# A change to a kernel

A Trainium2 kernel in raw Bass. Each change is traced through the code before it is run; then its result is given, and at the end why.

## The inputs

From the reference program:

~~~python
D_MODEL = 2048
BATCH = 1
SEQ = 128
DEPTH = 1
DEC_BATCH = 1
DEC_SEQ = 256
PAST_LEN = 128
GRID_W = 64
D_MIX = D_MODEL
GLA_WIDTH = D_MIX // 2
GLA_HEADS = 4
GLA_DV = GLA_WIDTH // GLA_HEADS
GLA_DK = GLA_DV // 2
GLA_KDIM = GLA_HEADS * GLA_DK
GLA_RANK = 16
GLA_TAU = 16.0
GLA_CHUNK = 64
HY_WIDTH = D_MIX - GLA_WIDTH
HY_ORDER = 2
HY_SHORT = 3
HY_BANDS = 16
HY_PE_DIM = 1 + 2 * HY_BANDS
HY_FILTER_HIDDEN = 64
HY_TARGET = 1e-2
HY_FAST_PCT = 0.3
HY_SLOW_PCT = 1.5
N_GROUPS = 4
EXP_PER_GROUP = 4
N_EXPERTS = N_GROUPS * EXP_PER_GROUP
TOP_K_IN_GROUP = 2
D_EXPERT = D_MODEL // 4
N_IN_COLS = 2 * GLA_KDIM + 2 * GLA_WIDTH + 2 * GLA_RANK + (HY_ORDER + 1) * HY_WIDTH
EPS = 1e-6
kernel_name = 'hybrid_gla_hyena_hmoe_diffusion_step'
~~~

The reference program's inputs, by name, type and shape:

~~~text
x_prompt: float32 [1, 128, 2048]
x_sample: float32 [1, 256, 2048]
c: float32 [1, 2048]
state_gla_fwd: float32 [1, 1, 4, 128, 256]
state_gla_bwd: float32 [1, 1, 4, 128, 256]
c_ctx: float32 [2048]
w_ada: float32 [1, 2048, 12288]
b_ada: float32 [1, 12288]
g_pre_mix: float32 [1, 2048]
g_post_mix: float32 [1, 2048]
g_pre_ffn: float32 [1, 2048]
g_post_ffn: float32 [1, 2048]
w_in: float32 [1, 2048, 6176]
w_dec_f: float32 [1, 16, 512]
b_dec_f: float32 [1, 512]
w_dec_b: float32 [1, 16, 512]
b_dec_b: float32 [1, 512]
g_gla: float32 [1, 256]
hy_conv_w: float32 [1, 3, 3072]
hy_conv_b: float32 [1, 3072]
hy_w1: float32 [1, 33, 64]
hy_b1: float32 [1, 64]
hy_w2: float32 [1, 64, 64]
hy_b2: float32 [1, 64]
hy_w3: float32 [1, 64, 4096]
hy_freq: float32 [1, 64]
hy_bias: float32 [1, 2, 1024]
g_hy: float32 [1, 1024]
w_out: float32 [1, 2048, 2048]
w_router_grp: float32 [1, 2048, 4]
b_router_grp: float32 [1, 4]
w_router_exp: float32 [1, 2048, 16]
b_router_exp: float32 [1, 16]
w_exp_gate: float32 [1, 16, 2048, 512]
w_exp_up: float32 [1, 16, 2048, 512]
w_exp_down: float32 [1, 16, 512, 2048]
~~~

## The kernel

This version passes the check below. Parts that the changes do not touch are left out, as marked.

~~~python
import math
from contextlib import ExitStack
import numpy as np
import concourse.bass as bass
from concourse import mybir
F32 = mybir.dt.float32
I32 = mybir.dt.int32
ALU = mybir.AluOpType
ACT = mybir.ActivationFunctionType
AX = mybir.AxisListType
P = 128
D = 2048
KT = D // P
SEQ, DEC = 128, 256
NT = (SEQ + DEC) // P
TOK = NT * P
COND = [0, 1, 1]
HEADS, DK, DV, CHUNK = 4, 128, 256, 64
NCH = TOK // CHUNK
# ... lines 20 to 23 left out
BANDS, HID = 16, 64
PE_DIM = 1 + 2 * BANDS
NG, EPG = 4, 4
NE = NG * EPG
DE = 512
EPS = 1e-6
NCOL = 512
COL_Q, COL_K, COL_V, COL_G = 0, 512, 1024, 2048
COL_LR, COL_HY = 3072, 3104
SLOT = 4096
RING = 3
BLK = 64
MAXB = NE + (2 * TOK - 2) // BLK
Y_ROWS = NE * BLK + 3 * DEC
NO_ROW = 4096
MAGIC = 1.5 * 2.0 ** 23
TWO_PI_HI = 6.28125
TWO_PI_LO = 2 * math.pi - TWO_PI_HI
PI_SAFE = 3.1415925
TILES = [[0], [1, 2]]
NROW = 6
COS, SIN, COS_ODD, SIN_ODD, BACK = 0, 1, 2, 3, 4
NTAB = 10
def shape_constants():
    ident = np.eye(P, dtype=np.float32)
    tri = np.triu(np.ones((P, P), np.float32), 1)
    sel = np.zeros((P, 2, P), np.float32)
    for j in range(4):
        for c in range(2):
            sel[32 * j + c, c] = 1
    total = np.zeros((P, 32), np.float32)
    for j in range(4):
        total[32 * j + np.arange(NG + NE), np.arange(NG + NE)] = 1
# ... lines 57 to 64 stand in the diff
    masks[:, 0] = same & (i[:, None] <= i[None, :])
    masks[:, 1] = same & (i[:, None] >= i[None, :])
    w = (i + 0.5) * np.pi / P
    even, odd = np.outer(i, w), np.outer(i + 0.5, w)
    ahead = [np.cos(even), np.sin(even), np.cos(odd), np.sin(odd)]
    back = [m.T / n for m, n in zip(ahead[:2] + ahead, (P, P, 2 * P, 2 * P, 2 * P, 2 * P))]
    dft = np.stack(ahead + back, 1)
    pe, decay = np.zeros((PE_DIM, TOK), np.float32), np.zeros((P, NT, HYW), np.float32)
    bands = np.linspace(1e-4, BANDS - 1, BANDS, dtype=np.float32).astype(np.float64)
    rate = np.abs(np.linspace(math.log(1e-2) / 1.5, math.log(1e-2) / 0.3, HYW, dtype=np.float32))
    for tiles in TILES:
        n = P * len(tiles)
        for a, t in enumerate(tiles):
            taps = (len(tiles) * i + a).astype(np.float64)
            ang = (2 * np.pi * taps / n)[:, None] * bands
            t01 = taps / (n - 1)
            pe[:, t * P:(t + 1) * P] = np.concatenate([t01[:, None], np.cos(ang), -np.sin(ang)], 1).T
            decay[:, t] = np.exp(-t01[:, None] * rate.astype(np.float64))
    return dict(k_base=base, k_masks=masks, k_dft=dft.astype(np.float32).reshape(P, -1), k_pe=pe, k_decay=decay)
N_ROWS = BLK + MAXB + 2 + TOK // BLK + MAXB + 1
class Engine:
    def __init__(self, eng, step_sem):
        self.e, self.step, self.n, self.last = eng, step_sem, {}, None
    def op(self, ins, sem=None):
        sem = self.step if sem is None else sem
        ins.then_inc(sem, 1)
        self.n[sem.name] = self.n.get(sem.name, 0) + 1
        self.last = (sem, self.n[sem.name])
    def sync(self):
        self.e.wait_ge(*self.last)
# ... lines 95 to 99 left out
AT_GAIN = AT_MOD + 6 * NCOL
# ... lines 101 to 103 left out
def build(nc, T):
    ctx = ExitStack()
    with ctx:
        def sb(name, shape, dt=F32):
            return ctx.enter_context(nc.sbuf_tensor("s_" + name, shape, dt))
        sems = {}
        def S(name):
            if name not in sems:
                sems[name] = ctx.enter_context(nc.semaphore(name))
            return sems[name]
        mem = sb("mem", [P, MEM])
        ring_mem = mem[:, 0:AT_ARENA]
        arena = mem[:, AT_ARENA:AT_HT]
# ... lines 117 to 123 stand in the diff
        attm = sb("attm", [P, 2, 2, P])
        sT = sb("sT", [P, KT, 32])
        modT = sb("modT", [P, 2, 2, KT])
        colA = sb("colA", [P, 50])
        colB = sb("colB", [P, 96])
        hdn = sb("hdn", [P, TOK])
        stat = sb("stat", [P, 64])
        decs = sb("decs", [P, 2, HEADS, NCH])
        one_col = sb("one_col", [P, 2, 32])
        slot_i = sb("slot_i", [P, 2, NT], I32)
        wpair = sb("wpair", [P, 2, NT])
# ... lines 135 to 140 stand in the diff
        sel = base[:, 2 * P:4 * P].rearrange("p (c m) -> p c m", c=2)
        total = base[:, 4 * P:4 * P + 32]
        at_row = 4 * P + 32
        pos_row = base[:, at_row:at_row + BLK]
        blk_row = base[:, at_row + BLK:at_row + BLK + MAXB + 2]
# ... lines 146 to 151 stand in the diff
            assert start + n <= ARENA, (start, n)
            v = arena[0:rows, start:start + n]
            if len(shape) == 1:
                return v
            names = "abcde"[:len(shape)]
            sizes = dict(zip(names, shape))
# ... lines 158 to 161 left out
        w1s = region(24576, HID, rows=PE_DIM)
        w2s = region(24640, 2 * HID, rows=HID)
        pe_sb = region(24768, TOK, rows=PE_DIM)
        ftmp = region(23552, 2, TOK)
        rowsA = region(25856, P, rows=50)
        rowsB = region(25984, P, rows=96)
# ... lines 168 to 193 left out
        def at(start, *shape, rows=P):
            v = mem[0:rows, start:start + int(np.prod(shape))]
# ... lines 196 to 198 left out
        br = mem[:, AT_GAIN + 512:AT_GAIN + 512 + NG + NE]
        rt_at = [AT_GAIN + 544]
        rT = region(23040, TOK)
        def small(*shape):
            v = at(rt_at[0], *shape)
            rt_at[0] += int(np.prod(shape))
            assert rt_at[0] <= MEM
            return v
        r_log, r_ex, r_grp = small(NT, NG + NE), small(2, NT, 4), small(NT, 4)
        r_t4, r_pri, r_oh = small(NT, 4), small(NT, 4), small(2, NT, 4)
        r_top, r_t1, r_pg, r_m2 = small(NT), small(NT), small(NT), small(NT)
        r_one, r_pair, r_slot = small(2, NT, NE), small(NT, NE), small(NT, NE)
# ... lines 211 to 216 stand in the diff
        def weights(e, j):
            i = (LOADS_A_EXPERT * e + j) % len(MOE_SLOTS)
            return mem[:, MOE_SLOTS[i]:MOE_SLOTS[i] + SLOT].rearrange("p (k n) -> p k n", k=8 if j < 4 else 2)
        hgT = at(43008, KT, BLK)
        heT = at(43008 + KT * BLK, 4, BLK)
        hg = at(AT_MOD, D, rows=BLK)
        he = at(AT_MOD + D, DE, rows=BLK)
        sg = at(AT_GAIN + 512, DE, rows=BLK)
        ysl = at(AT_GAIN + 1024, 2, NCOL)
        yga_at = [MOE_SLOTS[i] + o for i in (6, 7, 8) for o in (0, D)]
# ... lines 227 to 232 stand in the diff
        uses, used = {}, {b: [] for b in range(8)}
        def nth_read(reader, key):
            names = used[uses[key][0]]
            return sum(reader in uses[k][1] for k in names[:uses[key][2]])
        def wait_read(eng, reader, key):
            eng.wait_ge(S(f"free_{reader}{uses[key][0]}"), nth_read(reader, key))
        def take(pe, bank, key, readers=("dve",)):
            assert key not in uses, key
            if used[bank]:
                for r in uses[used[bank][-1]][1]:
                    wait_read(pe, r, used[bank][-1])
            uses[key] = (bank, readers, len(used[bank]) + 1)
            used[bank].append(key)
        def filled(key):
            return S(f"full{uses[key][0]}")
        def read(eng, key):
            bank, _, nth = uses[key]
            eng.wait_ge(S(f"full{bank}"), nth)
            return bank
        def freed(reader, key):
            return S(f"free_{reader}{uses[key][0]}")
# ... lines 254 to 256 left out
        def next_slot(pe, src):
            i = len(loads)
            slot = i % RING if i < KT else (i - KT + 1) % 2
            nth = 1 + sum(n == slot for n, _ in loads)
# ... lines 261 to 263 left out
        def slot_done(ins, key=None):
            if key is None:
                n = 1 + sum(s is S("ring_used") for s, _ in released)
                ins.then_inc(S("ring_used"), 1)
                released.append((S("ring_used"), n))
            else:
                ins.then_inc(filled(key), 1)
                released.append((filled(key), uses[key][2]))
# ... lines 272 to 280 left out
        CHUNKS, PIECES = 16, 4
# ... lines 282 to 289 left out
        def piece_src(n):
            q, a, b = chunk_place(n // PIECES)
            rows = n % PIECES * 4 * P
# ... lines 293 to 303 left out
        def wait_chunk_summed(eng, m):
            if m in CLOSING:
                bank, _, nth = uses[chunk_key(m)]
# ... lines 307 to 316 left out
        def _(pe):
            mm, tr = nc.tensor.matmul, nc.tensor.transpose
# ... lines 319 to 321 left out
            tr(ps[:, 5, 0:50], rowsA, ident[0:50, 0:50]).then_inc(filled("colA"), 1)
            pe.wait_ge(S("in_rowsB"), 32)
            take(pe, 4, "colB")
            tr(ps[:, 4, 0:96], rowsB, ident[0:96, 0:96]).then_inc(filled("colB"), 1)
            pe.wait_ge(S("in_mlp"), 16 * 9)
            take(pe, 3, "hid1")
            mm(ps[0:HID, 3, 0:TOK], w1s, pe_sb, start=True, stop=True).then_inc(filled("hid1"), 1)
            def ada_sum(m):
# ... lines 330 to 340 left out
                mi.then_inc(filled(key) if m in CLOSING else S("chunk_summed"), 1)
            ada_at = [0]
            def ada_step():
# ... lines 344 to 346 left out
                for n in range(8):
# ... lines 348 to 353 left out
                    if k == KT - 1 and n == 3:
                        m.then_inc(filled(key), 1)
                slot_done(m, key if k == KT - 1 else None)
            def x_turn(kt):
# ... lines 358 to 360 left out
                m.then_inc(filled(f"xT{kt}"), 1)
            pe.wait_ge(S("sT_ready"), 2)
            for k in range(KT):
                ada_step()
                if k == KT - 8:
                    pe.wait_ge(S("hid_ready"), 1)
                    take(pe, 3, "hid2")
                    mm(ps[:, 3, 0:TOK], w2s, ftmp[0:HID, 1, :], start=True, stop=True).then_inc(filled("hid2"), 1)
# ... lines 369 to 372 left out
            def mod_columns(q, bank):
# ... lines 374 to 376 left out
                m.then_inc(filled(f"modT{q}"), 1)
# ... lines 378 to 381 left out
            def project_half(key, kind, w, col0, kh, readers=("act",), between=None, banks=(0, 1, 2, 3)):
                n = 4 if kind == "fm" else NT
                v = next_slot(pe, w_block(w, kh * 8 * P, col0))
                for m_ in range(n):
# ... lines 386 to 400 left out
                    if kh == 1 and m_ < n - 1:
                        m.then_inc(filled(bk), 1)
# ... lines 403 to 415 left out
            m.then_inc(filled("lr"), 1)
            wait_read(pe, "act", "lr")
            pe.wait_ge(S("in_dec"), 128)
            for d in range(2):
                for h in range(HEADS):
                    take(pe, 4 + h % 2, f"la{d}{h}", ("act", "dve"))
                    mm(ps[:, 4 + h % 2, 0:TOK], wdec[:, d, h * DK:(h + 1) * DK], lrT,
                       start=True, stop=True).then_inc(filled(f"la{d}{h}"), 1)
# ... lines 424 to 426 left out
            for d in range(2):
                pe.wait_ge(S("ks_ready"), d + 1)
                for t in range(NT):
# ... lines 430 to 432 left out
                    m.then_inc(filled(f"ks{d}{t}"), 1)
            project("g0", "tm", w_in, COL_G)
            project("g1", "tm", w_in, COL_G + NCOL)
            def gla_updates(h):
                wait_read(pe, "act", "ks12")
                wait_read(pe, "act", "v1_2")
                for i in range(5):
                    for d in range(2):
# ... lines 441 to 445 left out
                        m.then_inc(filled(f"upd{h}{i}{d}"), 1)
            def gla_scores(h, t):
# ... lines 448 to 451 left out
                m.then_inc(filled(f"att{h}{t}"), 1)
            def gla_output(h, t):
# ... lines 454 to 467 left out
                m.then_inc(filled(f"o{h}{t}"), 1)
# ... lines 469 to 475 left out
            def hy_turn(hb, part):
                wait_read(pe, "dve", f"hy{hb}{part}_3")
                for t in range(NT):
# ... lines 479 to 483 left out
                    m.then_inc(filled(key), 1)
            def transform(src, table, key, bank, readers):
                take(pe, bank, key, readers)
                mm(ps[:, bank, :], dft[:, table, :], src, start=True, stop=True).then_inc(filled(key), 1)
            def filter_taps(ho):
# ... lines 489 to 491 left out
                for t in range(NT):
                    for d in range(2):
                        half, key = slice(HID * d, HID * (d + 1)), f"f{ho}{t}{d}"
                        take(pe, (7, 4, 5, 6, 7, 4)[2 * t + d], key)
                        mm(ps[:, uses[key][0], :], hdn[half, t * P:(t + 1) * P], w3[half, :], start=True,
                           stop=True).then_inc(filled(key), 1)
            def filter_norms(ho):
                pe.wait_ge(S("absf_ready"), NT * (ho + 1))
                for s, tiles in enumerate(TILES):
# ... lines 501 to 503 left out
                    m.then_inc(filled(f"norm{ho}{s}"), 1)
# ... lines 505 to 520 left out
            def conv_back(ho):
                for t in range(NT):
# ... lines 523 to 527 left out
                    m.then_inc(filled(f"c{ho}{t}"), 1)
# ... lines 529 to 544 left out
            def turn_y(g, banks):
                pe.wait_ge(*((S("ygla_ready"), NT * HEADS), (S("yhy_ready"), NT))[g])
                for kt in range(8):
# ... lines 548 to 554 left out
                    m.then_inc(filled(f"yT{g}{kt}"), 1)
# ... lines 556 to 574 left out
            for t in range(NT):
                pe.wait_ge(S("x2_scaled"), t + 1)
                for g in range(4):
# ... lines 578 to 582 left out
                    m.then_inc(filled(key), 1)
# ... lines 584 to 587 left out
            for k in range(KT):
                j = k % 4
                m = mm(ps[32 * j:32 * j + 32, 5, 0:TOK], wr[:, k, :], hT[:, k, :], start=(k < 4), stop=(k >= KT - 4),
                       skip_group_check=True)
            m.then_inc(filled("routerT"), 1)
            def turn_back(t):
                for g in range(4):
                    key, bank = f"h2{t}{g}", (0, 1, 2, 4)[g]
                    take(pe, bank, key, ("act",))
                    for i in range(4):
                        m = tr(ps[:, bank, i * P:(i + 1) * P], hT[:, 4 * g + i, t * P:(t + 1) * P], ident)
                    m.then_inc(filled(key), 1)
            turn_back(0)
            wait_read(pe, "act", "routerT")
            take(pe, 6, "router")
            for t in range(NT):
                m = mm(ps[:, 6, t * 32:t * 32 + 32], rT[:, t * P:(t + 1) * P], total, start=True, stop=True,
                       skip_group_check=True)
            m.then_inc(filled("router"), 1)
# ... lines 607 to 609 left out
            take(pe, 3, "rank")
            for t in range(NT):
                for s in range(t + 1):
                    mm(ps[:, 3, t * NE:(t + 1) * NE], tri if s == t else ones[:, :], r_pair[:, s, :], start=(s == 0),
                       stop=(s == t), skip_group_check=True)
            for s in range(NT):
                m = mm(ps[:, 3, NT * NE:(NT + 1) * NE], ones[:, :], r_pair[:, s, :], start=(s == 0),
                       stop=(s == NT - 1), skip_group_check=True)
            m.then_inc(filled("rank"), 1)
            def turn_rows():
                for i in range(2):
                    for q in range(8):
                        k = 8 * i + q
                        m = tr(ps[:, 2 + i, q * BLK:(q + 1) * BLK], hg[:, k:D:KT], ident[0:BLK, 0:BLK])
                    m.then_inc(S("x_turns"), 1)
            pe.wait_ge(S("slots_ready"), 1)
            take(pe, 7, "index")
            mm(ps[0:BLK, 7, 0:MAXB + 1], ones[:, 0:BLK], none_row, start=True, stop=False)
# ... lines 628 to 633 stand in the diff
            for j in range(LOADS_A_EXPERT):
                pe.sem_inc(S(f"used{j}"), 1)
            pe.sem_inc(S("x_turns"), 1)
            pe.wait_ge(S("x_gathered"), 16)
            turn_rows()
            def weights_in(e, j):
                i = LOADS_A_EXPERT * e + j
                pe.wait_ge(S(f"w{i % len(MOE_SLOTS)}"), 16 * (i // len(MOE_SLOTS) + 1))
            def expert_block(e, b):
                pe.wait_ge(S("he_ready"), b + 1)
                pe.wait_ge(S("x_turned"), b * 2 + 2)
                for kh in range(2):
                    for which in range(2):
                        weights_in(e, 2 * kh + which)
                    for k in range(8):
                        for which in range(2):
                            half = slice(BLK * which, BLK * (which + 1))
                            m = mm(ps[half, 0, :], hgT[:, kh * 8 + k, :], weights(e, 2 * kh + which)[:, k, :],
                                   start=(kh + k == 0), stop=(kh * 8 + k == KT - 1), skip_group_check=True)
                            if k == 7:
                                m.then_inc(S(f"used{2 * kh + which}"), 1)
                pe.wait_ge(S("x_gathered"), b * 16 + 32)
                pe.nop(nofuse=True)
                turn_rows()
                pe.wait_ge(S("he_ready"), b + 2)
                pe.nop(nofuse=True)
                for q in range(4):
                    m = tr(ps[:, 1, q * BLK:(q + 1) * BLK], he[:, q:DE:4], ident[0:BLK, 0:BLK])
                m.then_inc(S("he_turns"), 1)
                pe.wait_ge(S("he_turned"), b + 2)
                pe.wait_ge(S("y_read_act"), b + 1)
                pe.wait_ge(S("y_read_dve"), b + 1)
# ... lines 666 to 674 stand in the diff
            first = 0
            for e in range(NE):
                end = pe.value_load(tab_i[0:1, e:e + 1], min_val=1, max_val=MAXB)
                with pe.Fori(first, end) as b:
                    expert_block(e, b)
                first = end
            pe.wait_ge(S("y_read_act"), nblk + 1)
            pe.wait_ge(S("y_read_dve"), nblk + 1)
            pe.nop(nofuse=True)
            for c in range(2):
                for j in range(4):
                    key = f"gate1{j}{c}"
                    take(pe, 4 * c + j, key)
                    mm(ps[:, 4 * c + j, :], sel[32 * j:32 * j + 2, c, :], mod[32 * j:32 * j + 2, 5, :],
                       start=True, stop=True).then_inc(filled(key), 1)
        @block.sync
        def _(sp):
            sp.dma_start(rowsA[0:16, :], T["c_ctx"].rearrange("(k p) -> k p", p=P)).then_inc(S("in_rowsA"), 16)
            sp.dma_start(rowsA[16:32, :], T["c"][0].rearrange("(k p) -> k p", p=P)).then_inc(S("in_rowsA"), 16)
            sp.dma_start(rowsA[32:40, :], T["g_hy"][0].rearrange("(k p) -> k p", p=P)).then_inc(S("in_rowsA"), 16)
            sp.dma_start(rowsA[40:42, :], T["g_gla"][0].rearrange("(k p) -> k p", p=P)).then_inc(S("in_rowsA"), 16)
            sp.dma_start(rowsA[42:46, :], T["b_dec_f"][0].rearrange("(k p) -> k p", p=P)).then_inc(S("in_rowsA"), 16)
            sp.dma_start(rowsA[46:50, :], T["b_dec_b"][0].rearrange("(k p) -> k p", p=P)).then_inc(S("in_rowsA"), 16)
            sp.dma_start(base[:, :], T["k_base"]).then_inc(S("in_base"), 16)
# ... lines 699 to 740 left out
            sp.wait_ge(filled("router"), uses["router"][2])
# ... lines 742 to 761 left out
        def _(pool):
# ... lines 763 to 767 left out
            g.op(nc.gpsimd.memset(ones[:, :], 1.0))
# ... lines 769 to 777 left out
            bias = T["b_ada"][0].rearrange("(q j n) -> j q n", j=4, n=NCOL)
            for c in range(2):
                pool.dma_start(mod[c:P:32, :, :], bias).then_inc(S("in_rows"), 16)
            for i, name in enumerate(("g_pre_mix", "g_post_mix", "g_pre_ffn", "g_post_ffn")):
                for c in range(2):
                    pool.dma_start(gain[c:P:32, i, :], T[name].rearrange("a (j n) -> (a j) n", j=4)
# ... lines 784 to 787 left out
            for j in range(4):
                r = 32 * j
                pool.dma_start(wdec[r:r + RANK, 0, :], T["w_dec_f"][0]).then_inc(S("in_dec"), 16)
                pool.dma_start(wdec[r + RANK:r + 2 * RANK, 1, :], T["w_dec_b"][0]).then_inc(S("in_dec"), 16)
            pool.dma_start(masks[:, :, :], T["k_masks"]).then_inc(S("in_masks"), 16)
            w3v = T["hy_w3"][0].rearrange("h (d o c) -> h d o c", d=2, o=2)
# ... lines 794 to 799 left out
            for h in range(HEADS):
                if h == 0:
                    pool.wait_ge(S("ks_ready"), 2)
                else:
                    wait_read(pool, "dve", f"o{h - 1}2")
                for d, name in enumerate(("state_gla_fwd", "state_gla_bwd")):
                    pool.dma_start(Sst[:, d, 2, :], T[name][0, 0, h]).then_inc(S("in_s0"), 16)
                wait_read(pool, "dve", f"upd{h}11")
                for d, name in enumerate(("new_fwd", "new_bwd")):
# ... lines 809 to 815 stand in the diff
            pool.dma_start(dft, T["k_dft"].rearrange("p (i m) -> p i m", m=P)).then_inc(S("in_dft"), 16)
            for hb in range(2):
                for o in range(2):
                    ho = 2 * hb + o
                    cols = slice(hb * HALF, (hb + 1) * HALF)
                    if ho > 0:
                        pool.wait_ge(S("taps_read"), ho)
                        load_w3(hb, o)
                        if ho == 2:
                            pool.dma_start(decay, T["k_decay"][:, :, cols]).then_inc(S("in_decay"), 16)
                        pool.wait_ge(S("G_done"), ho)
                    pool.dma_start(biasr, T["hy_bias"][0, o:o + 1, cols].broadcast_to([P, HALF])).then_inc(S("in_bias"), 16)
# ... lines 828 to 842 left out
            wrg, wre = T["w_router_grp"][0], T["w_router_exp"][0]
            pool.dma_start(wr[:, :, 0:NG], wrg.rearrange("(k p) n -> p k n", p=P)).then_inc(S("in_router"), 16)
            pool.dma_start(wr[:, :, NG:NG + NE], wre.rearrange("(k p) n -> p k n", p=P)).then_inc(S("in_router"), 16)
            pool.dma_start(br[:, 0:NG], T["b_router_grp"].broadcast_to([P, NG])).then_inc(S("in_router"), 16)
            pool.dma_start(br[:, NG:NG + NE], T["b_router_exp"].broadcast_to([P, NE])).then_inc(S("in_router"), 16)
            pool.wait_ge(S("h_stored"), 16 * NT)
            pool.wait_ge(S("tables_ready"), 1)
            wait_read(pool, "dve", "index")
            nblk = pool.value_load(tab_i[0:1, NE - 1:NE], min_val=NE, max_val=MAXB)
            last = pool.value_load(tab_i[0:1, NE - 2:NE - 1], min_val=1, max_val=MAXB - 1)
            def fetch(b):
                pool.wait_ge(S("x_turns"), b * 2 + 1)
                pool.nop(nofuse=True)
                nc.gpsimd.tensor_copy(idx_now[:, :], idx_i[:, bass.ds(b, 1)]).then_inc(S("idx_in"), 1)
                pool.wait_ge(S("idx_in"), b + 1)
                pool.nop(nofuse=True)
                pool.indirect_dma_start(out=hg, out_offset=None, in_=h_dram,
                                        in_offset=bass.IndirectOffsetOnAxis(ap=idx_now[:, :], axis=0),
                                        bounds_check=TOK - 1, oob_is_err=False).then_inc(S("x_gathered"), 16)
            def gather_y(index, tiles):
                for t in tiles:
                    for r in range(2):
                        i = r * NT + t
                        pool.indirect_dma_start(out=yga[t][r], out_offset=None, in_=y_dram,
# ... lines 867 to 887 stand in the diff
        @block.scalar
        def _(act):
            a = Engine(act, S("act_step"))
            A = nc.scalar.activation
            def load(dst, src, sem):
                act.dma_start(dst, src).then_inc(S(sem), 16)
            load(rowsB[0:72, :], T["hy_conv_w"][0].rearrange("j (m p) -> (j m) p", p=P), "in_rowsB")
            load(rowsB[72:96, :], T["hy_conv_b"][0].rearrange("(m p) -> m p", p=P), "in_rowsB")
            b2, freq = T["hy_b2"].rearrange("a h -> h a"), T["hy_freq"].rearrange("a h -> h a")
            for dst, src in ((w1s, T["hy_w1"][0]), (w2s[:, 0:HID], T["hy_w2"][0]), (w2s[:, HID:2 * HID], T["hy_w2"][0]),
                             (pe_sb, T["k_pe"]), (fcol[0:HID, 0:1], T["hy_b1"].rearrange("a h -> h a")),
# ... lines 899 to 923 left out
            def h_columns(name):
                for kt in range(KT):
                    b = read(act, f"{name}{kt}")
# ... lines 927 to 970 left out
            for hb, part, ho in HYENA_BLOCKS:
# ... lines 972 to 976 left out
                for m_ in range(4):
                    key, c = f"hy{hb}{part}_{m_}", part * 8 + hb * 4 + m_
                    b = read(act, key)
                    a.op(A(hyT[:, m_, :], ps[:, b, 0:TOK], ACT.Identity, bias=colB[:, 72 + c:73 + c],
                           scale=colB[:, 24 + c:25 + c]), freed("act", key))
# ... lines 982 to 998 left out
            def y_columns(g):
                for kt in range(8):
                    key = f"yT{g}{kt}"
                    b = read(act, key)
                    c = 40 + kt % 2 if g == 0 else 32 + kt
                    a.op(A(hT[:, 8 * g + kt, :], ps[:, b, 0:TOK], ACT.Copy, scale=colA[:, c:c + 1]), freed("act", key))
# ... lines 1005 to 1010 left out
            def h_columns2(t):
                for g in (0, 2):
                    b = read(act, f"h2T{t}{g}")
                    for i in range(4):
                        kt = 4 * g + i
                        a.op(A(hT[:, kt, t * P:(t + 1) * P], ps[:, b, i * P:(i + 1) * P], ACT.Identity,
                               bias=modT[:, 0, COND[t], kt:kt + 1], scale=modT[:, 1, COND[t], kt:kt + 1]),
                             freed("act", f"h2T{t}{g}") if i == 3 else None)
# ... lines 1019 to 1026 stand in the diff
            for nb in range(4):
                for t in range(NT):
                    key = f"wo{nb}_{t}"
                    b = read(act, key)
# ... lines 1031 to 1036 stand in the diff
                    if nb == 3:
                        norm_tile(t)
            h_columns2(1)
            h_columns2(2)
            b = read(act, "routerT")
            a.op(A(rT, ps[:, b, 0:TOK], ACT.Copy), freed("act", "routerT"))
            def h_rows(t):
                for g in range(4):
                    b = read(act, f"h2{t}{g}")
                    a.op(A(h_tm[:, t, g * NCOL:(g + 1) * NCOL], ps[:, b, :], ACT.Copy), freed("act", f"h2{t}{g}"))
# ... lines 1047 to 1049 left out
            h_rows(1)
            h_rows(2)
            def turned(value):
                for i in range(2):
                    act.wait_ge(S("x_turns"), value + i)
                    A(hgT[:, 8 * i:8 * i + 8, :].rearrange("p k s -> p (k s)"), ps[:, 2 + i, :],
# ... lines 1056 to 1064 stand in the diff
                act.wait_ge(S("he_ready"), b + 1)
# ... lines 1066 to 1078 stand in the diff
            weigh(0)
            for t in range(NT):
                if t + 1 < NT:
                    weigh(t + 1)
                act.wait_ge(S("y_added"), t + 1)
                squares(yga[t][0], y_sb[:, 0, :], 32 + t)
# ... lines 1085 to 1087 left out
        def _(dve):
# ... lines 1089 to 1091 left out
            def inverse_roots(col, n):
                rms_n[0] += 1
                dve.wait_ge(S("rms"), rms_n[0])
                v.op(ve.reciprocal(stat[:, col:col + n], stat[:, col:col + n]))
                v.sync()
            v.op(ve.memset(stat[:, 62:63], EPS), S("eps_ready"))
            b = read(dve, "colA")
            v.op(ve.tensor_copy(colA[:, :], ps[:, b, 0:50]), freed("dve", "colA"))
            b = read(dve, "colB")
            v.op(ve.tensor_copy(colB[:, :], ps[:, b, 0:96]), freed("dve", "colB"))
            def sine_argument(key, bcol, n_rows):
                b = read(dve, key)
                u, n = ftmp[0:n_rows, 0, :], ftmp[0:n_rows, 1, :]
                v.op(ve.tensor_scalar(u, ps[0:n_rows, b, 0:TOK], fcol[0:n_rows, bcol:bcol + 1], fcol[0:n_rows, 2:3],
                                      ALU.add, ALU.mult),
                     freed("dve", key))
# ... lines 1108 to 1140 left out
            def ada_pieces(m, which):
# ... lines 1142 to 1144 left out
                for i in which:
                    n = PIECES * m + i
                    dve.wait_ge(S(f"piece{n % 2}"), 32 * (n // 2 + 1))
                    for k in range(4):
                        for c in range(2):
# ... lines 1150 to 1152 left out
                            else:
                                if c == 0:
                                    v.sync()
                                last = (k == 3 and c == 1)
# ... lines 1157 to 1159 left out
                if which[-1] == PIECES - 1:
                    dve.sem_inc(S("chunk_ready"), 1)
# ... lines 1162 to 1191 left out
            LAST = (CHUNK - 1, 0)
            chunks = lambda x: x.rearrange("p h (c s) -> p (h c) s", s=CHUNK)
            for d in range(2):
# ... lines 1195 to 1201 left out
                last = chunks(Bb[d])[:, :, LAST[d]:LAST[d] + 1].to_broadcast([P, HEADS * NCH, CHUNK])
# ... lines 1203 to 1219 left out
            def state_updates(h):
                for i in range(5):
# ... lines 1222 to 1225 left out
                    for d in range(2):
                        c, old, new = SCAN[d][i]
                        key = f"upd{h}{i}{d}"
                        upd, sem = ps[:, read(dve, key), 0:DV], freed("dve", key)
# ... lines 1230 to 1272 left out
            def filter_sums(ho, meanwhile):
# ... lines 1274 to 1280 left out
                dve.sem_inc(S("taps_read"), 1)
# ... lines 1282 to 1287 left out
                dve.wait_ge(filled(f"norm{ho}1"), uses[f"norm{ho}1"][2])
# ... lines 1289 to 1388 left out
            def h_columns2(t):
                for g in (1, 3):
                    b = read(dve, f"h2T{t}{g}")
                    for i in range(4):
                        kt = 4 * g + i
                        v.op(ve.tensor_scalar(hT[:, kt, t * P:(t + 1) * P], ps[:, b, i * P:(i + 1) * P],
                                              modT[:, 1, COND[t], kt:kt + 1], modT[:, 0, COND[t], kt:kt + 1],
                                              ALU.mult, ALU.add), freed("dve", f"h2T{t}{g}") if i == 3 else None)
# ... lines 1397 to 1413 left out
            for nb in range(4):
# ... lines 1415 to 1422 left out
                for t in range(NT):
                    b = read(dve, f"wo{nb}_{t}")
                    v.op(ve.tensor_tensor(y_sb[:, t, js], y_sb[:, t, js], ps[:, b, :], ALU.mult), freed("dve", f"wo{nb}_{t}"))
                    if nb == 3:
                        v.sync()
                        norm_tile(t)
            h_columns2(1)
            h_columns2(2)
            for i in range(4):
                v.op(ve.memset(r_pri[:, :, i:i + 1], float(4 - i)))
            b = read(dve, "router")
            lg = ps[:, b, 0:NT * 32].rearrange("p (t e) -> p t e", e=32)[:, :, 0:NG + NE]
            dve.wait_ge(S("in_router"), 64)
            def step(ins, sem=None):
                v.op(ins, sem)
                v.sync()
            def over(x, n):
                return x.unsqueeze(2).to_broadcast([P, NT, n])
            step(ve.tensor_tensor(r_log, lg, br.unsqueeze(1).to_broadcast([P, NT, NG + NE]), ALU.add), freed("dve", "router"))
            def first_largest(x, out, top):
                step(ve.tensor_reduce(top, x, AX.X, ALU.max))
                step(ve.tensor_tensor(r_t4, x, over(top, 4), ALU.is_equal))
                step(ve.tensor_tensor(r_t4, r_t4, r_pri, ALU.mult))
                step(ve.tensor_reduce(r_t1, r_t4, AX.X, ALU.max))
                step(ve.tensor_tensor(out, r_t4, over(r_t1, 4), ALU.is_equal))
            glog, elog = r_log[:, :, 0:NG], r_log[:, :, NG:NG + NE]
            first_largest(glog, r_grp, r_top)
            step(ve.tensor_tensor(r_ex[:, 0], glog, over(r_top, 4), ALU.subtract))
# ... lines 1451 to 1455 left out
            step(ve.tensor_reduce(r_ex[:, 1].rearrange("p t e -> p (t e)"), r_sel.rearrange("p t (e g) -> p (t e) g", g=NG),
                                  AX.X, ALU.add))
            step(ve.tensor_reduce(r_top, r_ex[:, 1], AX.X, ALU.max))
            step(ve.tensor_tensor(r_ex[:, 1], r_ex[:, 1], over(r_top, 4), ALU.subtract), S("exp_arg"))
            dve.wait_ge(S("exp_done"), 1)
            step(ve.tensor_reduce(r_pg, r_ex[:, 0], AX.X, ALU.add))
            step(ve.reciprocal(r_pg, r_pg))
            first_largest(r_ex[:, 1], r_oh[:, 0], r_top)
# ... lines 1464 to 1480 stand in the diff
                                  over_row.unsqueeze(1).to_broadcast([P, NE, TOK // BLK]), ALU.is_gt))
            step(ve.tensor_reduce(r_nb, r_cmp, AX.X, ALU.add))
            step(ve.tensor_tensor_scan(r_end, ones[:, 0:NE], r_nb, 0.0, ALU.mult, ALU.add))
            step(ve.tensor_tensor(r_first, r_end, r_nb, ALU.subtract))
            rank = ps[:, b, 0:NT * NE].rearrange("p (t e) -> p t e", e=NE)
            step(ve.scalar_tensor_tensor(out=r_slot, in0=r_first.unsqueeze(1).to_broadcast([P, NT, NE]), scalar=float(BLK),
                                         in1=rank, op0=ALU.mult, op1=ALU.add), freed("dve", "rank"))
# ... lines 1488 to 1490 left out
            step(ve.tensor_reduce(r_sl, r_one.rearrange("p r t e -> p (r t) e"), AX.X, ALU.add))
# ... lines 1492 to 1495 left out
            v.op(ve.tensor_tensor(r_blk, r_step[:, :, 0:MAXB + 1], r_step[:, :, 1:MAXB + 2], ALU.subtract))
            step(ve.scalar_tensor_tensor(out=r_pos, in0=r_n, scalar=-float(BLK), in1=r_sl, op0=ALU.mult, op1=ALU.add))
            for i in range(2 * NT):
                v.op(ve.tensor_scalar(r_tok[:, i, :], pos_row, r_pos[:, i:i + 1], tok_less[:, i % NT:i % NT + 1],
                                      ALU.is_equal, ALU.mult), S("slots_ready") if i == 2 * NT - 1 else None)
# ... lines 1501 to 1507 stand in the diff
            step(ve.tensor_tensor(r_pos, r_sl, r_n, ALU.add))
            v.op(ve.tensor_copy(early_i[:, :], r_pos))
            step(ve.tensor_tensor(r_n, r_sl, r_n, ALU.subtract))
            step(ve.tensor_scalar(r_n, r_n, float(NO_ROW), None, ALU.add))
            step(ve.tensor_copy(late_i[:, :], r_n), S("slots_split"))
            dve.wait_ge(S("tables_ready"), 1)
            nblk = dve.value_load(tab_i[0:1, NE - 1:NE], min_val=NE, max_val=MAXB)
            for name in ("he_ready", "he_turned", "y_read_dve"):
                dve.sem_inc(S(name), 1)
            with dve.Fori(0, nblk) as b:
                dve.wait_ge(S("used3"), b + 2)
                dve.wait_ge(S("sg_ready"), b + 1)
                ve.tensor_tensor(he, sg, ps[0:BLK, 0, :], ALU.mult).then_inc(S("he_ready"), 1)
# ... lines 1521 to 1529 stand in the diff
                y0, y1 = yga[t]
                dve.wait_ge(S(f"y_gathered{t}1"), 32 if t == 0 else 16)
                v.op(ve.scalar_tensor_tensor(out=y0, in0=y1, scalar=wpair[:, 1, t:t + 1], in1=y0, op0=ALU.mult,
                                             op1=ALU.add), S("y_added"))
                v.sync()
                if t < 2:
                    for j in range(4):
                        read(dve, f"gate1{j}{t}")
# ... lines 1538 to 1548 left out
_INS = ["x_prompt", "x_sample", "c", "state_gla_fwd", "state_gla_bwd", "c_ctx", "w_ada", "b_ada", "g_pre_mix",
# ... lines 1550 to 1552 left out
_OUTS = [("y_prompt", (1, SEQ, D)), ("y_sample", (1, DEC, D)), ("new_fwd", (1, 1, HEADS, DK, DV)),
         ("new_bwd", (1, 1, HEADS, DK, DV))]
def kernel(**inputs):
# ... lines 1556 to 1558 left out
    arrays = {name: np.ascontiguousarray(inputs[name]) for name in _INS}
    arrays.update(shape_constants())
    T = {name: nc.dram_tensor("in_" + name, a.shape, mybir.dt.from_np(a.dtype), kind="ExternalInput").ap()
         for name, a in arrays.items()}
    for name, shape in _OUTS:
        T[name] = nc.dram_tensor("out_" + name, shape, F32, kind="ExternalOutput").ap()
    build(nc, T)
    r = run_bass_kernel_spmd(nc, [{"in_" + name: a for name, a in arrays.items()}], core_ids=[0])
    return tuple(r.results[0]["out_" + name] for name, _ in _OUTS)
~~~

## The check

Each version is built for the chip and then run in the instruction-level simulator with its race detector on. The run must end, and the outputs must be finite and agree with the reference within bounds. A version can fail by a data race, a semaphore race, a deadlock, NaN or inf, wrong values, a read of memory that it has not written, or a refusal by the build. The simulator fills memory that was never written with NaN and refuses most reads of bytes that still belong to an earlier tile.

## Change 1, to the kernel above

~~~diff
--- before.py
+++ after.py
@@ -57,8 +57,11 @@
     rows = np.concatenate([np.arange(BLK) - BLK, BLK * np.arange(MAXB + 2), BLK * np.arange(TOK // BLK) + 0.5,
                            np.full(MAXB + 1, TOK / P)])
     rows[BLK + MAXB + 2] = -0.5
+    i_half = np.arange(P)[:, None]
     tokens = np.arange(P)[:, None] + P * np.arange(NT)[None, :] - TOK
-    base = np.concatenate([ident, tri, sel.reshape(P, 2 * P), total, np.tile(rows, (P, 1)), tokens], 1).astype(np.float32)
+    store = 2 * (i_half % BLK + BLK * np.arange(MAXB)[None, :]) + i_half // BLK
+    base = np.concatenate([ident, tri, sel.reshape(P, 2 * P), total, np.tile(rows, (P, 1)), tokens, store],
+                          1).astype(np.float32)
     masks = np.zeros((P, 2, P), np.int32)
     i = np.arange(P)
     same = (i[:, None] // CHUNK) == (i[None, :] // CHUNK)
@@ -117,7 +120,7 @@
         hT = mem[:, AT_HT:AT_MOD].rearrange("p (k t) -> p k t", k=KT)
         mod = mem[:, AT_MOD:AT_GAIN].rearrange("p (q n) -> p q n", q=6)
         gain = mem[:, AT_GAIN:MEM].rearrange("p (q n) -> p q n", q=4)
-        base = sb("base", [P, 4 * P + 32 + N_ROWS + NT])
+        base = sb("base", [P, 4 * P + 32 + N_ROWS + NT + MAXB])
         masks = sb("masks", [P, 2, P], I32)
         ones = sb("ones", [P, P])
         reset = sb("reset", [P, TOK])
@@ -135,6 +138,8 @@
         tab_i = sb("tab_i", [P, NE], I32)
         idx_i = sb("idx_i", [BLK, MAXB + 1], I32)
         idx_now = sb("idx_now", [BLK, 1], I32)
+        store_i = sb("store_i", [P, MAXB + 2], I32)
+        store_now = sb("store_now", [P, 1], I32)
         early_i = sb("early_i", [P, 2 * NT], I32)
         late_i = sb("late_i", [P, 2 * NT], I32)
         ident, tri = base[:, 0:P], base[:, P:2 * P]
@@ -146,6 +151,7 @@
         over_row = base[:, at_row + BLK + MAXB + 2:at_row + BLK + MAXB + 2 + TOK // BLK]
         none_row = base[:, at_row + N_ROWS - MAXB - 1:at_row + N_ROWS]
         tok_less = base[:, at_row + N_ROWS:at_row + N_ROWS + NT]
+        store_row = base[:, at_row + N_ROWS + NT:at_row + N_ROWS + NT + MAXB]
         ps = ctx.enter_context(nc.psum_tensor("ps", [P, 8, NCOL], F32))
         def region(start, *shape, rows=P):
             n = int(np.prod(shape))
@@ -211,6 +217,7 @@
         r_nb, r_end, r_first, r_cmp = small(NE), small(NE), small(NE), small(NE, TOK // BLK)
         r_sl, r_n, r_pos = small(2 * NT), small(2 * NT), small(2 * NT)
         r_step, r_blk, r_tok = small(2 * NT, MAXB + 2), small(2 * NT, MAXB + 1), small(2 * NT, BLK)
+        r_store = small(MAXB)
         r_sel = at(rt_at[0], NT, EPG * NG)
         small(NT * EPG * NG)
         junk = region(25600, DV)
@@ -227,6 +234,7 @@
         yga = [[at(yga_at[2 * t + r], D) for r in range(2)] for t in range(NT)]
         h_dram = nc.dram_tensor("h_rows", [TOK, D], F32).ap()
         y_dram = nc.dram_tensor("y_slots", [Y_ROWS, D], F32).ap()
+        y_halves = y_dram.rearrange("r (c n) -> (r c) n", c=2)
         gate_dram = nc.dram_tensor("gate_rows", [2, D], F32).ap()
         x_rows = [T["x_prompt"][0], T["x_sample"][0, 0:P], T["x_sample"][0, P:2 * P]]
         out_rows = [T["y_prompt"][0], T["y_sample"][0, 0:P], T["y_sample"][0, P:2 * P]]
@@ -628,6 +636,11 @@
             for i in range(2 * NT):
                 m = mm(ps[0:BLK, 7, 0:MAXB + 1], r_tok[:, i, :], r_blk[:, i, :], start=False, stop=(i == 2 * NT - 1))
             m.then_inc(filled("index"), 1)
+            take(pe, 6, "index_low")
+            mm(ps[BLK:P, 6, 0:MAXB + 1], ones[:, 0:BLK], none_row, start=True, stop=False)
+            for i in range(2 * NT):
+                m = mm(ps[BLK:P, 6, 0:MAXB + 1], r_tok[:, i, :], r_blk[:, i, :], start=False, stop=(i == 2 * NT - 1))
+            m.then_inc(filled("index_low"), 1)
             wait_read(pe, "act", "h223")
             pe.wait_ge(S("tables_ready"), 1)
             nblk = pe.value_load(tab_i[0:1, NE - 1:NE], min_val=NE, max_val=MAXB)
@@ -666,9 +679,9 @@
                 for kh in range(2):
                     weights_in(e, 4 + kh)
                     for k in range(2):
-                        for n in range(4):
-                            half = slice(BLK * (n % 2), BLK * (n % 2 + 1))
-                            m = mm(ps[half, 4 + n // 2, :], heT[:, 2 * kh + k, :],
+                        for n in (0, 2, 1, 3):
+                            half = slice(BLK * (n // 2), BLK * (n // 2 + 1))
+                            m = mm(ps[half, 4 + n % 2, :], heT[:, 2 * kh + k, :],
                                    weights(e, 4 + kh)[:, k, n * NCOL:(n + 1) * NCOL],
                                    start=(kh + k == 0), stop=(kh + k == 2), skip_group_check=True)
                     m.then_inc(S(f"used{4 + kh}"), 1)
@@ -809,7 +822,7 @@
                     pool.dma_start(T[name][0, 0, h], Sst[:, d, 1, :]).then_inc(S("state_out"), 16)
             for i in range(3):
                 rows = slice((NE * BLK) + i * DEC, (NE * BLK) + (i + 1) * DEC)
-                pool.dma_start(y_dram[rows, :], T["x_sample"][0]).then_inc(S("y_filled"), 16)
+                pool.dma_start(y_dram[rows, :], T["x_sample"][0]).then_inc(S("y_stored"), 16)
             wait_read(pool, "dve", "o32")
             wait_read(pool, "act", "o32")
             pool.dma_start(decay, T["k_decay"][:, :, 0:HALF]).then_inc(S("in_decay"), 16)
@@ -867,21 +880,40 @@
                                                 in_offset=bass.IndirectOffsetOnAxis(ap=index[:, i:i + 1], axis=0),
                                                 bounds_check=Y_ROWS - 1, oob_is_err=False
                                                 ).then_inc(S(f"y_gathered{t}{r}"), 16)
-            with pool.Fori(0, nblk) as b:
+            def store(i):
+                nc.gpsimd.tensor_copy(store_now[:, :], store_i[:, bass.ds(i, 1)]).then_inc(S("store_in"), 1)
+                pool.wait_ge(S("store_in"), i + 1)
+                pool.nop(nofuse=True)
+                pool.wait_ge(S("y_read_act"), i)
+                pool.nop(nofuse=True)
+                pool.wait_ge(S("y_read_dve"), i)
+                pool.nop(nofuse=True)
+                pool.indirect_dma_start(out=y_halves, out_offset=bass.IndirectOffsetOnAxis(ap=store_now[:, :], axis=0),
+                                        in_=ysl.rearrange("p a n -> p (a n)"), in_offset=None,
+                                        bounds_check=2 * Y_ROWS - 1, oob_is_err=False).then_inc(S("y_stored"), 16)
+            with pool.Fori(0, 2) as b:
                 fetch(b)
+            pool.wait_ge(S("store_rows"), 1)
+            for _ in range(2):
+                pool.sem_inc(S("store_in"), 1)
+            with pool.Fori(2, nblk) as b:
+                fetch(b)
+                store(b)
             pool.wait_ge(S("in_gate"), 16 * NT)
             pool.wait_ge(S("x_gathered"), nblk * 16)
             pool.nop(nofuse=True)
             pool.dma_start(gate_dram[1:2, 0:1], gate_dram[0:1, 0:1]).then_inc(S("x_gathered"), 16)
-            pool.wait_ge(S("y_stored"), last * 32 + 1)
+            store(nblk)
+            pool.wait_ge(S("y_stored"), last * 16 + 48)
             pool.nop(nofuse=True)
             pool.wait_ge(S("slots_split"), 1)
             i = LOADS_A_EXPERT * NE - 1
             pool.wait_ge(S(f"w{i % len(MOE_SLOTS)}"), 16 * (i // len(MOE_SLOTS) + 1))
             gather_y(early_i, range(1))
+            store(nblk + 1)
             for r in range(2):
                 pool.wait_ge(S(f"y_gathered0{r}"), 16)
-            pool.wait_ge(S("y_stored"), nblk * 32 + 1)
+            pool.wait_ge(S("y_stored"), nblk * 16 + 48)
             pool.nop(nofuse=True)
             gather_y(late_i, range(1))
             gather_y(slot_i.rearrange("p r t -> p (r t)"), range(1, NT))
@@ -1019,8 +1051,6 @@
             def norm_tile(t):
                 act.wait_ge(S("squares_summed"), t + 1)
                 roots(24 + t, 1, D)
-                if t == 2:
-                    h_columns2(0)
                 act.wait_ge(S("x2_ready"), t + 1)
                 squares(x_sb[:, t, :], h_tm[:, t, :], 28 + t)
                 roots(28 + t, 1, D)
@@ -1031,6 +1061,8 @@
                     wait_read(act, "dve", key)
                     if (nb, t) == (0, 0):
                         a.sync()
+                    if (nb, t) == (3, 2):
+                        h_columns2(0)
                     c = 36 + 4 * t + nb
                     a.op(A(h_tm[:, t, nb * NCOL:(nb + 1) * NCOL], ps[:, b, :], ACT.Square,
                            accum_out=stat[:, c:c + 1]), freed("act", key))
@@ -1056,9 +1088,7 @@
                       ACT.Copy).then_inc(S("x_turned"), 1)
             act.wait_ge(S("tables_ready"), 1)
             nblk = act.value_load(tab_i[0:1, NE - 1:NE], min_val=NE, max_val=MAXB)
-            act.wait_ge(S("y_filled"), 16 * 3)
             act.sem_inc(S("y_read_act"), 1)
-            act.sem_inc(S("y_stored"), 1)
             turned(2)
             with act.Fori(0, nblk) as b:
                 act.wait_ge(S("used3"), b + 2)
@@ -1066,13 +1096,8 @@
                 A(sg, ps[BLK:2 * BLK, 0, :], ACT.Silu).then_inc(S("sg_ready"), 1)
                 turned(b * 2 + 4)
                 act.wait_ge(S("used5"), b + 2)
-                act.wait_ge(S("y_stored"), b * 32 + 1)
+                act.wait_ge(S("y_stored"), b * 16 + 48)
                 A(ysl[:, 0, :], ps[:, 4, :], ACT.Copy).then_inc(S("y_read_act"), 1)
-                act.wait_ge(S("y_read_act"), b + 2)
-                act.wait_ge(S("y_read_dve"), b + 2)
-                rows = y_dram[bass.ds(b * BLK, BLK), :].rearrange("r (a c n) -> r a c n", a=2, c=2)
-                for c in range(2):
-                    act.dma_start(rows[:, :, c, :], ysl[c * BLK:(c + 1) * BLK, :, :]).then_inc(S("y_stored"), 16)
             def weigh(t):
                 act.wait_ge(S(f"y_gathered{t}0"), 32 if t == 0 else 16)
                 a.op(A(yga[t][0], yga[t][0], ACT.Copy, scale=wpair[:, 0, t:t + 1]), S("y_weighed"))
@@ -1464,17 +1489,17 @@
             step(ve.scalar_tensor_tensor(out=r_ex[:, 0], in0=r_oh[:, 0], scalar=-2.0, in1=r_ex[:, 1], op0=ALU.mult,
                                          op1=ALU.add))
             first_largest(r_ex[:, 0], r_oh[:, 1], r_m2)
-            step(ve.tensor_tensor(r_t1, r_m2, r_top, ALU.add))
-            step(ve.reciprocal(r_t1, r_t1))
-            step(ve.tensor_tensor(r_pg, r_pg, r_t1, ALU.mult))
-            step(ve.tensor_tensor(wpair[:, 0, :], r_pg, r_top, ALU.mult))
-            step(ve.tensor_tensor(wpair[:, 1, :], r_pg, r_m2, ALU.mult))
             for r in range(2):
                 for g in range(NG):
                     gg = r_grp[:, :, g:g + 1].to_broadcast([P, NT, EPG])
                     v.op(ve.tensor_tensor(r_one[:, r, :, g * EPG:(g + 1) * EPG], r_oh[:, r], gg, ALU.mult))
             v.sync()
             step(ve.tensor_tensor(r_pair, r_one[:, 0], r_one[:, 1], ALU.add), S("pairs_ready"))
+            step(ve.tensor_tensor(r_t1, r_m2, r_top, ALU.add))
+            step(ve.reciprocal(r_t1, r_t1))
+            step(ve.tensor_tensor(r_pg, r_pg, r_t1, ALU.mult))
+            step(ve.tensor_tensor(wpair[:, 0, :], r_pg, r_top, ALU.mult))
+            step(ve.tensor_tensor(wpair[:, 1, :], r_pg, r_m2, ALU.mult))
             b = read(dve, "rank")
             count = ps[:, b, NT * NE:(NT + 1) * NE]
             step(ve.tensor_tensor(r_cmp, count.unsqueeze(2).to_broadcast([P, NE, TOK // BLK]),
@@ -1501,7 +1526,13 @@
             v.op(ve.tensor_copy(tab_i[:, :], r_end), S("tables_ready"))
             v.op(ve.tensor_copy(slot_i.rearrange("p r t -> p (r t)"), r_sl))
             b = read(dve, "index")
-            v.op(ve.tensor_copy(idx_i[:, :], ps[0:BLK, b, 0:MAXB + 1]), freed("dve", "index"))
+            v.op(ve.tensor_copy(idx_i[:, :], ps[0:BLK, b, 0:MAXB + 1]))
+            v.op(ve.tensor_scalar(r_store[0:BLK, :], ps[0:BLK, b, 0:MAXB], float(TOK), 2.0 * NO_ROW, ALU.is_ge, ALU.mult),
+                 freed("dve", "index"))
+            b = read(dve, "index_low")
+            step(ve.tensor_scalar(r_store[BLK:P, :], ps[BLK:P, b, 0:MAXB], float(TOK), 2.0 * NO_ROW, ALU.is_ge, ALU.mult),
+                 freed("dve", "index_low"))
+            v.op(ve.tensor_tensor(store_i[:, 2:MAXB + 2], r_store, store_row, ALU.add), S("store_rows"))
             v.op(ve.tensor_scalar(r_first[:, 0:1], r_end[:, NE - 2:NE - 1], float(BLK), None, ALU.mult))
             v.sync()
             step(ve.tensor_scalar(r_n, r_sl, r_first[:, 0:1], float(NO_ROW), ALU.is_ge, ALU.mult))
@@ -1521,9 +1552,9 @@
                 dve.wait_ge(S("he_turns"), b + 1)
                 ve.tensor_copy(heT.rearrange("p k s -> p (k s)"), ps[:, 1, 0:4 * BLK]).then_inc(S("he_turned"), 1)
                 dve.wait_ge(S("used5"), b + 2)
-                dve.wait_ge(S("y_stored"), b * 32 + 1)
+                dve.wait_ge(S("y_stored"), b * 16 + 48)
                 ve.tensor_copy(ysl[:, 1, :], ps[:, 5, :]).then_inc(S("y_read_dve"), 1)
-            dve.wait_ge(S("y_stored"), nblk * 32 + 1)
+            dve.wait_ge(S("y_stored"), nblk * 16 + 48)
             dve.nop(nofuse=True)
             def combine(t):
                 dve.wait_ge(S("y_weighed"), t + 1)
~~~

### Trace

1. Hunks, in order.
 - Constants: `store` is appended to `base`. `base` grows by MAXB = 27 columns, and `store_row` views them.
 - New SBUF: `store_i` [128, 29] and `store_now` [128, 1], both int32. `r_store` is `small(27)`.
 - `y_halves` views `y_dram` as [3584, 1024].
 - PE: new group `index_low` in bank 6, partitions 64 to 127. The expert output loop swaps banks and halves.
 - Pool: the fills now count on `y_stored`. `store(i)` scatters `ysl`, and the loop is split at 2.
 - Act: `h_columns2(0)` moves, and the two `dma_start` stores and the `y_filled` wait go.
 - DVE: the `wpair` arithmetic moves after `pairs_ready`. It also builds `r_store` and `store_i`. The `y_stored` counts change from 32b+1 to 16b+48.

2. Do the constants address the right rows? `store = 2 * (i_half % BLK + BLK * block) + i_half // BLK`. Partition 70, block 3 gives 2*(6+192)+1 = 397, which is row 198, second half. The largest value is 2*(63+64*26)+1 = 3455, below `2 * Y_ROWS - 1` = 3583. Padding has index `TOK` = 384, so `is_ge` gives 1, and 8192 is added, which is out of bounds and skipped. The views follow `tok_less` without overlap. This closes.

3. Does `r_store` fit? `rt_at` starts at AT_GAIN+544 and MEM is AT_GAIN+2048, so 1504 columns are free. The earlier pieces sum to 60+24+12+12+12+24+12+96+48+48+48+96+18+174+168+384 = 1236. Adding 27 and `r_sel` 48 gives 1311. It fits. `r_store` lies inside the half `ysl[:, 1, :]`, but DVE writes that half only after PE has passed `he_ready`. DVE increments that after its synced steps that follow the read of `r_store`.

4. Is `index_low` legal and ordered? `take(pe, 6, "index_low")` waits for the DVE read of `router`. The group starts with `start=True` in its own quadrants. The outputs are at partitions 64 to 127 and DVE reads the same partitions. PE reads `r_tok` and `r_blk` after `slots_ready`. `idx_i` loses its own `freed`, but the next DVE instruction signals it, and the Trainium skill gives VectorE a strict FIFO queue; the printed code signals on the last of a run elsewhere too. `gate12`-style later uses of bank 6 find `index_low` freed. This closes.

5. Does the swapped expert loop match the store? n=1 gives half 0, bank 5; n=2 gives half 1, bank 4. So `ysl[c half, a]` holds columns 1024c+512a. A flattened row of 1024 is half c of a token, as `y_halves` expects. Each bank and half starts once at `kh + k == 0`. This closes.

6. Are the semaphore counts right? Fills give 48. Block b of Act and DVE waits `b * 16 + 48`, so b stores are complete. `store(2)` waits `y_read_act` 2: the initial 1 plus block 0. So `store(i)` stores block i-2. `store_in` is raised by 2, so the first copy makes 3 = i+1. Middle trip i=10: `store_in` 11, `y_read` 10, block 8. Tail: `store(nblk)` stores block nblk-2 and `store(nblk + 1)` block nblk-1, with column nblk+1 at most 28, the last of 29. Columns 0 and 1 are never read. Only one store is in flight at a time, because the y_read of block i-2 follows `y_stored` of all earlier ones. No foreign increment can meet a wait.

7. Could it deadlock? `fetch(b)` needs `x_turns` 2b+1, reached in block b-2. `store(b)` needs block b-2 read, and block b-2 needs gather b-1, already issued. Before the last block, the `x_gathered` raise by the gate DMA precedes `store(nblk)`. No cycle is seen here. The moved `h_columns2(0)` now precedes the Square of `wo3_2`. Whether an `h2T0` bank needs `wo3_2` freed depends on lines 556 to 582, which are left out. No finding rests there.

8. Who orders `store_now`? The write is the first line of `store(i)`: `nc.gpsimd.tensor_copy(store_now[:, :], ...)`. The waits on `y_read_act` and `y_read_dve` come after it. The previous `store(i-1)` gave `store_now[:, :]` to an indirect DMA as its offsets. Is that DMA complete before the copy?
 Trip i=3: `store(2)` issues its DMA and `y_stored` will become 64. `fetch(3)` waits `x_turns` 7, which is 1 plus three `turn_rows` of 2. The third is in block 1, after PE's `x_gathered` wait of 48. That proves gathers 0 to 2, and `fetch(2)` was issued before `store(2)`, so it proves nothing of the store. PE reaches that `turn_rows` before its own `y_read` waits in block 1.
 Act's and DVE's wait for 64 is in block 1's output copy, later still. Then Pool copies `idx_now`, issues gather 3, and overwrites `store_now`. No wait on `y_stored` at 64 lies between.

9. Does an order on Pool close it? The Trainium skill says Q7 cores build the descriptors, and that a Pool instruction's core share may run ahead of other cores. The wait on `idx_in` for `fetch(3)` does make every core pass a later instruction, so on silicon descriptor generation would probably be over. A detector that holds an indirect DMA's operands until its completion semaphore would not accept that. `idx_now` has the stronger guard: `x_turns` 2b+1 implies gather b-1 landed. `store_now` lacks the matching guard. At the tail, `store(nblk)` follows `in_gate` and `x_gathered` waits but none on `y_stored`, and before `store(nblk + 1)` the only `y_stored` wait is `last * 16 + 48`, which need not cover the store of block nblk-2. The suspicion stays open.

10. What do skipped padding rows leave in `y_dram`? Before, each block wrote all 64 rows, and the fills covered rows 1024 to 1791. Now padding rows below 1024 are never written. The gathers name only real slots: `early_i` and `late_i` add `NO_ROW` to the rest, and those are skipped. By rows touched this is sound. If a gather's source were checked as a whole table, unwritten rows would count, and the fills hint at that, but no printed line shows it.

11. Does `store(nblk + 1)` collide with the early gather? That gather names slots below `last` blocks, and the store covers block nblk-1, at or above `last`. The rows are disjoint. The `wpair` move keeps its synced order.

12. Weighing: counts, addresses and space close. The open fault is the overwrite of `store_now` while the earlier scatter that uses it as offsets has no completion wait, first met at i=3. It holds on every schedule for which the detector counts offsets as read until completion. The unwritten padding rows rank second. The forecast is a data race on `store_now`, with a pass if offsets are taken at issue.

Verdict before the run: it fails with a data race (chance of passing: 45 in 100).

### Result

The version failed with a data race.

~~~text
RaceCondition: Single-core race (core 0)
WRITE(s_store_now) without proper synchronization with prior op READ(s_store_now) that updates y_stored to 64, but this WRITE only waited on y_stored >= 48.
Prior Instruction I-5097 :  PL DMACopy out=[dt.float32@y_slots_set:[[1024, 3584], [1, 1024]]] in=[dt.float32@s_mem_set+48640:[[49664, 128], [1, 1024]], dt.int32@s_store_now_set:[[1, 128], [1, 1]], R[Pool_val_3583_5095]] queue=qPoolDynamic mode=Copy oob_is_err=False cce_op=AluOpType.bypass single_packet=False ant_dge_precooked=False  update:S[y_stored]+=16
Current Instruction I-5086 :  PL TensorCopy out=[dt.int32@s_store_now_set:[[1, 128], [1, 1]]] in=[dt.int32@s_store_i_set:R[Pool_tmp_5087][[29, 128], [1, 1]]]  update:S[store_in]++1
~~~

## Trying a fix

Step 8 found this: the message's copy into `store_now` is trip i=3, and the prior read is `store(2)`, whose scatter raises `y_stored` from 48 to 64. The missing guard is `i * 16 + 16` before the copy, inside `store`, which also covers both tail calls.

~~~diff
--- before.py
+++ after.py
@@ -882,4 +882,6 @@
                                                 ).then_inc(S(f"y_gathered{t}{r}"), 16)
             def store(i):
+                pool.wait_ge(S("y_stored"), i * 16 + 16)
+                pool.nop(nofuse=True)
                 nc.gpsimd.tensor_copy(store_now[:, :], store_i[:, bass.ds(i, 1)]).then_inc(S("store_in"), 1)
                 pool.wait_ge(S("store_in"), i + 1)
~~~

Before `store(i)` there are three fills and i-2 scatters, so 48 + 16(i-2) = 16i + 16: 48 at i=2, 64 at i=3. All of them are already issued, so the wait adds no cycle. The chief remaining risk lies behind this fault: padding rows of `y_dram` below 1024 stay unwritten, and a whole-table source check in the gathers would refuse them. The early gather beside `store(nblk + 1)` is a smaller risk. Chance of passing: 66 in 100.

The patched version passed the check.

The run confirms the added wait, but the version was not run on a chip. The patch cures the fault: `store_now` is refilled only once every earlier scatter has landed. It gives up the overlap of that copy with the previous scatter. Moving the copy below both `y_read` waits is another place, since block i-2 waits `(i - 2) * 16 + 48` before it raises them. The pass met neither of the forecast's two risks on these inputs.

## Why change 1 failed

The deciding rule is the detector's, shown by the message: an indirect DMA's offsets count as read until its completion increment. Before the change the stores were Act's `dma_start` calls, with the row given by `bass.ds(b * BLK, BLK)`, so there was no offsets buffer to refill.

For the chip the case is unclear. The Trainium skill says Q7 cores generate the descriptors and that consecutive Pool instructions are no barrier between cores. The run was in the simulator, so when a chip last reads the offsets stays open here.

The trace in hindsight. Steps 8 and 9 decided it, and both hold. The first result settles step 9's doubt about the detector: offsets are held until completion. Step 9's "would probably be over" on silicon is a guess that stays open.

Step 7 left the `h_columns2(0)` move open because of left-out lines; the patched version ran to the end with that move in place.

Step 10's doubt, `y_dram` rows below 1024 that padding skips, is answered for this check and these inputs: the patched version leaves them unfilled and passed. Step 11's disjoint rows for `store(nblk + 1)` and the early gather also met no refusal.

To carry over. When a loop stages offsets in one buffer for an indirect DMA, check that a wait implying the previous DMA's completion stands before the copy that refills the buffer, not merely before the next DMA.
